# A change to a kernel

A Trainium2 kernel in raw Bass. Each change is traced through the code before it is run; then its result is given, and at the end why.

## The inputs

From the reference program:

~~~python
D_MODEL = 1024
BATCH = 1
SEQ = 512
DEPTH = 2
NSA_HEADS = 8
NSA_GROUPS = 2
NSA_HPG = NSA_HEADS // NSA_GROUPS
NSA_DK = 64
NSA_DV = 64
CMP_BLOCK = 32
CMP_STRIDE = 16
SLC_BLOCK = 64
N_SELECT = 16
WINDOW = 512
MLA_HEADS = 8
MLA_NOPE = 64
MLA_ROPE = 32
MLA_V = 64
MLA_Q_RANK = 384
MLA_KV_RANK = 256
ROPE_THETA = 10000.0
D_FF = 2816
N_MOD = 9
Q_BLOCK = 128
NORM_EPS = 1e-6
IN_SPLITS = (
    NSA_HEADS * NSA_DK,
    NSA_GROUPS * NSA_DK,
    NSA_GROUPS * NSA_DV,
    NSA_GROUPS * NSA_DK,
    NSA_GROUPS * NSA_DV,
    NSA_GROUPS * NSA_DK,
    NSA_GROUPS * NSA_DV,
    3 * NSA_HEADS,
    MLA_Q_RANK,
    MLA_KV_RANK,
    MLA_ROPE,
    2 * D_MODEL,
)
IN_TOTAL = sum(IN_SPLITS)
DEPTH_2 = 1
N_BRANCH = 4
BRANCH_WIDTH = 512
ML_HEADS = 4
ML_DK = 128
ML_DV = 128
FX_HEADS = 4
FX_DH = 128
LRU_WIDTH = 512
LRU_BLOCKS = 8
LRU_BLOCK = 64
CONV_WIDTH = 4
LRU_C = 8.0
GLA_HEADS = 4
GLA_DK = 64
GLA_DV = 128
GLA_RANK = 16
GLA_TAU = 16.0
D_FF_2 = 4 * D_MODEL
CHUNK = 64
def setup_inputs(seed=0):
    out = dict(first_inputs(seed))
    for name, value in second_inputs(seed + 1).items():
        if name != "x":
            out[name + "_2"] = value
    return out
def setup_inputs(seed=0):
    import zlib
    import numpy as np
    out = dict(_drawn_inputs(seed))
    spreads = {}
    factors = {'mla_q_norm': 8.0, 'mla_kv_norm': 3.878, 'fx_qnorm_g_2': 2.933, 'fx_knorm_g_2': 2.751}
    for name, (base, spread) in spreads.items():
        noise = np.random.default_rng([zlib.crc32(name.encode()), seed]).standard_normal(out[name].shape)
        drawn = base * np.exp(spread * noise) if base else spread * noise
        out[name] = __import__('jax').numpy.asarray(drawn.astype(out[name].dtype))
    for name, factor in factors.items():
        out[name] = (out[name] * factor).astype(out[name].dtype)
    return out
~~~

## The kernel

This version passes the check below. Parts that the changes do not touch are left out, as marked.

~~~python
S = 512
DM = 1024
FF1 = 22
FF2 = 32
NRAW = 5
NW = 3
AHEAD = 2
CHUNK_FF = 11
def chunks(n, step):
    return [(a, min(step, n - a)) for a in range(0, n, step)]
def plan():
    t, side = [], []
# ... lines 13 to 17 left out
    def pair(n0, c0, n1, c1):
# ... lines 19 to 112 left out
def columns():
    at, n = {}, 0
# ... lines 115 to 120 left out
        at[name] = (n, w)
        n += w
    return at, n
class Signal:
    def __init__(self, sem):
        self.sem, self.n, self.at, self.counted = sem, 0, {}, False
    def up(self, *keys, frees=None):
        self.n += 1
        for k in keys + ((("free", frees),) if frees else ()):
            if self.counted:
                assert self.at[k] >= self.n, k
            else:
                self.at[k] = self.n
        return self.sem, 1
    def mark(self, key):
        assert not self.counted or self.at[key] == self.n, key
        self.at[key] = self.n
    def now(self):
        return self.sem, self.n
    def __getitem__(self, key):
        return self.sem, self.at[key] if self.counted else 0
class Waits:
    def __init__(self, eng=None):
        self.eng, self.seen = eng, {}
    def wait_ge(self, sem, n):
        if self.seen.get(sem.name, 0) < n:
            self.seen[sem.name] = n
            if self.eng is not None:
                self.eng.wait_ge(sem, n)
class Blank:
# ... lines 151 to 153 left out
    tensor_tensor_reduce = tensor_tensor_scan = tensor_reduce = reduce_sum = tensor_copy = reciprocal = op
    memset = affine_select = dma_start = then_inc = op
class Tiles:
    def __init__(self, todo):
        self.todo, self.i, self.side = todo, 0, []
    def get(self, name, k0, c0):
        t = self.todo[self.i]
        assert (t[0], t[1], t[3]) == (name, k0, c0), (t, name, k0, c0)
        self.i += 1
        return self.i - 1
class Clock:
    def __init__(self, n):
        self.n, self.m, self.k, self.done = n, 0, 0, []
    def step(self):
        at = (self.m, self.k)
        self.k += 1
        if self.k == 4:
            self.done.append(self.m)
            self.m, self.k = self.m + 1, 0
        return at
# ... lines 174 to 191 stand in the diff
    F32, F32R = mybir.dt.float32, mybir.dt.float32r
    ALU, ACT, AX = mybir.AluOpType, mybir.ActivationFunctionType, mybir.AxisListType
    MUL, ADD, SUB, MAX, MIN = ALU.mult, ALU.add, ALU.subtract, ALU.max, ALU.min
    todo = plan()
    cols, ncol = columns()
    slot, before, split = {}, {}, [i for i, t in enumerate(todo) if t[5]]
# ... lines 198 to 203 left out
    def sb(ctx, name, shape, dt=F32):
        return ctx.enter_context(nc.sbuf_tensor(f"s_{name}", shape, dt))
    ps = [top.enter_context(nc.psum_tensor(f"ps{i}", [128, 512], F32)) for i in range(8)]
# ... lines 207 to 213 left out
    acc = sb(top, "acc", [128, 512])
    tmp = [sb(top, f"tmp{i}", [128, 512]) for i in range(4)]
    mod = sb(top, "mod", [128, 144])
    small = sb(top, "small", [128, 96])
    with ExitStack() as c:
        fh = sb(c, "fh", [128, CHUNK_FF, 512], F32R)
        fl = sb(c, "fl", [128, CHUNK_FF, 512], F32R)
        crow = sb(c, "crow", [128, 1024])
        more = sb(c, "more", [128, 512])
# ... lines 223 to 229 stand in the diff
            vc = sb(c1, "vc", [128, 4, 128])
            kc = sb(c1, "kc", [128, 64])
            dist = sb(c1, "dist", [128, 512])
            mq = sb(c1, "mq", [128, 8, 512])
            mk = sb(c1, "mk", [128, 8, 512])
            mv = sb(c1, "mv", [128, 4, 512])
            with ExitStack() as c2:
                qh, ql = sb(c2, "qh", [128, 3, 512], F32R), sb(c2, "ql", [128, 3, 512], F32R)
# ... lines 238 to 246 stand in the diff
        yh, yl = sb(c, "yh", [128, 8, 512], F32R), sb(c, "yl", [128, 8, 512], F32R)
    with ExitStack() as c:
        merged = sb(c, "merged", [128, 8, 512])
        bh, bl = sb(c, "bh", [128, 4, 512], F32R), sb(c, "bl", [128, 4, 512], F32R)
        sg = sb(c, "sg", [128, 8, 512])
# ... lines 252 to 291 left out
    kv = [[mq[:, 2 * i + j, :] for j in range(2)] for i in range(2)]
    hv, hk = mq[0:64, 7, 0:128], mq[:, 7, 128:160]
    hrep, sm = (mq[:, 7, a:a + n].rearrange("p (a b) -> p a b", b=32) for a, n in ((160, 128), (288, 96)))
    bcmp, pc, p5 = (mk[:, 2 * i:2 * i + 2, :].rearrange("p a b -> p (a b)") for i in range(3))
    ckv, rope = oB[:, 0:2, :], oB[:, 2:4, :]
    cq, acc2 = mq[:, 4:7, :], mk[:, 7, :]
    v31 = lambda ap: ap.rearrange("p (h n) -> p h n", n=32)[:, :, 0:31]
# ... lines 299 to 304 stand in the diff
        return wh[slot[i]][:, k * w:(k + 1) * w]
    def w_lo(i, k):
        w = todo[i][4]
        return wl[slot[i]][:, k * w:(k + 1) * w]
    def sem(name):
        return top.enter_context(nc.semaphore(name))
# ... lines 311 to 315 left out
    s_pe, s_act, s_dve, s_pool = (Signal(sem(n)) for n in ("pe_done", "act_done", "dve_done", "pool_done"))
# ... lines 317 to 319 left out
    def table(name):
        return s_table, 16 * tables_at.get(name, 0)
    bank_of = {}
    def bank(g):
        return ps[bank_of[g]]
    stages = [("f10", "g10", "u10", "d10", FF1), ("f20", "g20", "u20", "d20", FF1), ("f11", "g11", "u11", "d11", FF1),
              ("f21", "g21", "u21", "d21", FF1), ("up", "up2", None, "dn2", FF2)]
# ... lines 327 to 333 stand in the diff
        in_bank, gate_now = {}, {}
        def take(g, b=None):
            if b is None:
                b = ring[0][ring[1] % len(ring[0])]
                ring[1] += 1
            last = in_bank.get(b)
            in_bank[b] = g
            bank_of[g] = b
            if last is not None:
                for s in (s_act, s_dve):
                    if ("free", last) in s.at:
                        pe.wait_ge(*s["free", last])
            return ps[b]
        def get(name, k0, c0):
            i = tiles.get(name, k0, c0)
# ... lines 349 to 357 left out
        def three(o, i, k, h, l, first, last):
            TE.matmul(o, w_hi(i, k), h, start=first, stop=False)
            TE.matmul(o, w_lo(i, k), h, start=False, stop=False)
            return TE.matmul(o, w_hi(i, k), l, start=False, stop=last)
        def fm(g, name, nk, c, h, l, key, k0=0, r0=0):
            o = take(g)
            for a, n in chunks(nk, 8):
                i = get(name, k0 + a, c * 128)
                for j in range(n):
                    k = a + j
                    pe.wait_ge(*s_dve[(*key, r0 + k)])
                    ins = three(o[:, :], i, j, h[:, k, :], l[:, k, :], k == 0, k == nk - 1)
                ins.then_inc(*s_pe.up(("w", i), ("ps", g)))
                side()
        def fm_pair(g0, n0, c0, g1, n1, c1, key, tiles2=None):
            i0, i1 = tiles2 or (get(n0, 0, c0 * 128), get(n1, 0, c1 * 128))
# ... lines 374 to 380 left out
        def tm(g, name, nk, w, per, h, l, key):
            os = [take((g, b)) for b in range(4)]
            for k0, n in chunks(nk, per):
                i = get(name, k0, 0)
                for b in range(4):
                    o = os[b][:, 0:w]
                    for j in range(n):
# ... lines 388 to 391 left out
                        ins = TE.matmul(o, h[:, k, sl(b)], w_lo(i, j), start=False, stop=k == nk - 1)
                    done = [("ps", (g, b))] if k0 + n == nk else []
                    if b == 3 or done:
                        ins.then_inc(*s_pe.up(*done, *([("w", i)] if b == 3 else [])))
        def sums(o, at, ap):
            for b in range(4):
                ins = TE.matmul(o[:, at + b:at + b + 1], ap[:, sl(b)], ones[:, 0:1], start=True, stop=True)
            return ins
        def row(g, dg):
            o = take(g)
            for b in range(4):
                pe.wait_ge(*s_dve["diag", g, b])
                ins = TE.matmul(o[:, sl(b)], ones, dg[:, sl(b)], start=True, stop=True)
# ... lines 405 to 411 left out
        def ffn(st, first=None):
# ... lines 413 to 429 left out
        def scores(g, b, q, k, L):
            o = take(("S", g), b)
            TE.matmul(o[:, 0:L], q, k, start=True, stop=True).then_inc(*s_pe.up(("ps", ("S", g))))
        def turn(g, b, p, L):
            o = take(("T", g), b)
            pe.wait_ge(*s_dve["p", g])
            for j in range(L // 128):
                ins = TE.transpose(o[:, sl(j)], p[:, sl(j)], ident)
            ins.then_inc(*s_pe.up(("ps", ("T", g))))
        def mix(l):
# ... lines 440 to 449 left out
            for j8 in range(4):
                t = [get(f"c1{n}{l}", 0, j8 * 1024) for n in "kv"]
                for jj in range(8):
                    j = 8 * j8 + jj
                    for i in range(2):
                        pe.wait_ge(*s_dve["kv", st, i])
                        src = kv[i][j // 16].rearrange("p (n s) -> p n s", s=16)[:, j // 16:j // 16 + 31, j % 16]
                        ins = TE.matmul(o[32 * i:32 * i + 31, 0:128], src, raw[t[i] % NRAW][:, sl(jj)], start=j == 0, stop=j == 31)
                ins.then_inc(*s_pe.up(("raw", t[0]), ("raw", t[1]), *([("ps", ("c1", st))] if j8 == 3 else [])))
# ... lines 459 to 463 left out
            TE.transpose(o[:, 0:64], hv, ident[0:64, 0:64]).then_inc(*s_pe.up(("ps", ("hT", st))))
            down(1)
            i = get(f"c2{l}", 0, 0)
            o = take(("c2", st))
            pe.wait_ge(*s_dve["hk", st])
            TE.matmul(o[:, 0:31], raw[i % NRAW][:, 0:128], hk[:, 0:31], start=True, stop=True)
            TE.matmul(o[:, 128:256], mq[:, 7, 160:288], raw[i % NRAW][:, 128:256], start=True, stop=True).then_inc(*s_pe.up(("raw", i), ("ps", ("c2", st))))
            down(2)
            pe.wait_ge(*s_act["q", st, 3])
            pe.wait_ge(*s_dve["vc", st])
            for i in range(4):
                o = take(("cs", st, i))
                for hh in range(4):
                    ins = TE.matmul(o[:, 64 * hh:64 * hh + 64], oA[:, hh, sl(i)], kc[:], start=True, stop=True)
                ins.then_inc(*s_pe.up(("ps", ("cs", st, i))))
            down(3)
            down(4)
            o = take(("ms2", st, 0))
            pe.wait_ge(*s_pool["cq", st, 2])
            sums(o, 0, acc)
            pe.wait_ge(*s_pool["ckv", st, 4])
            sums(o, 4, acc2).then_inc(*s_pe.up(("ps", ("ms2", st, 0))))
            o = take(("ms2", st, 1))
# ... lines 487 to 490 left out
            for i in range(4):
                o = take(("pT", st, i))
                pe.wait_ge(*s_pool["p5", st])
                for g in range(2):
                    ins = TE.transpose(o[:, sl(g)], p5[:, 256 * i + 128 * g:256 * i + 128 * g + 128], ident)
                ins.then_inc(*s_pe.up(("ps", ("pT", st, i))))
            for h in range(8):
                fm(("uq", st, h), f"uq{l}", 3, h, qh, ql, ("cq", st))
                if h == 2:
                    row(("rk", st), acc)
            for i in range(4):
                fm(("uk", st, i), f"uk{l}", 2, i, ch, cl, ("ckv", st))
# ... lines 503 to 541 stand in the diff
                for x_, h_, l_ in (("A", oAh, oAl), ("B", oBh, oBl)):
                    fm(("g" + x_, st, m), f"g{x_}{l}", 8, m, uh, ul, ("u", st))
                    fm(("w" + x_, st, m), f"w{x_.lower()}{l}", 4, m, h_, l_, ("o" + x_, st))
            for m in range(8):
                fm(("wo", st, m), f"wo{l}", 8, m, yh, yl, ("y", st))
            s_pe.mark(("end", st))
        def gate(c, b):
            m, k = c.step()
            g = ("zg", c.n, m)
            if k == 0:
                gate_now["at"] = (take(g, b), get("zg", 0, 128 * (8 * c.n + m)))
            o, i = gate_now["at"]
            three(o[:, :], i, 2 * k, uh[:, 2 * k, :], ul[:, 2 * k, :], k == 0, False)
            ins = three(o[:, :], i, 2 * k + 1, uh[:, 2 * k + 1, :], ul[:, 2 * k + 1, :], False, k == 3)
            if k == 3:
                ins.then_inc(*s_pe.up(("w", i), ("ps", g)))
# ... lines 558 to 563 left out
        def head_norm(br, sq, c):
            fill(c, 4)
            o = take(("hs", br))
            for h in range(4):
                pe.wait_ge(*s_pool["hsq", br, h])
                ins = sums(o, 4 * h, sq[:, h, :])
            ins.then_inc(*s_pe.up(("ps", ("hs", br))))
# ... lines 571 to 581 left out
        def second():
# ... lines 583 to 591 left out
            for j in range(4):
                ins = TE.transpose(o[:, 4 * j:4 * j + 4], lai[:, sl(j)], ident[0:4, 0:4])
            ins.then_inc(*s_pe.up(("ps", ("acol",))))
            for h in range(4):
# ... lines 596 to 598 left out
                TE.matmul(mb[:], sel, lmx[:], start=True, stop=True).then_inc(*s_pe.up(("ps", ("mb", h))))
                pe.wait_ge(*s_dve["fmx"])
                TE.matmul(eb[:], sel, lfm[:], start=True, stop=True).then_inc(*s_pe.up(("ps", ("eb", h))))
# ... lines 602 to 623 left out
            for i in range(8):
                pe.wait_ge(*s_pool["xsq", i])
                ins = sums(o, 4 * i, xsq[:, i, :])
# ... lines 627 to 636 left out
            for j in range(4):
                ins = TE.transpose(o[:, 4 * j:4 * j + 4], ffx[32:36, sl(j)], ident[32:36, 32:36])
# ... lines 639 to 645 left out
            for t in range(16 + 6):
# ... lines 647 to 651 left out
                if 0 <= t - 6 < 16:
# ... lines 653 to 657 left out
                    for j in range(i + 1):
                        ins = TE.matmul(bank(("xo", h))[:, sl(i)], xv[:, j, sl(h)], xT[n % 3][:, sl(j)], start=j == 0, stop=j == i)
# ... lines 660 to 692 left out
            for i in range(2):
                o = take(("kT", i))
                pe.wait_ge(*s_dve["kd", i])
                for j in range(4):
                    ins = TE.transpose(o[:, sl(j)], ghs[:, 2 + i, sl(j)], ident)
# ... lines 698 to 700 left out
            for i in range(2):
                pe.wait_ge(*s_act["kdT", i])
                os = [take(("ds", i, p)) for p in range(2)]
                for n in range(7):
                    p0 = 64 * (n % 2)
                    for g in range(2):
                        h = 2 * i + g
                        ins = TE.matmul(os[n % 2][64 * g:64 * g + 64, sl(n // 2)], gE[p0:p0 + 64, i, 128 * (n // 2) + 64 * g:128 * (n // 2) + 64 * g + 64],
# ... lines 709 to 711 left out
            for h in range(4):
# ... lines 713 to 715 left out
                for j in range(4):
                    ins = TE.matmul(o[:, sl(j)], gqk[p0:p0 + 64, 2 + i, sl(j)], gqk[p0:p0 + 64, i, sl(j)], start=True, stop=True)
# ... lines 718 to 722 left out
                for j in range(4):
                    TE.matmul(o[:, sl(j)], gv[:, j, sl(h)], tmp[h][:, sl(j)], start=True, stop=False)
                    for n in (2 * j, 2 * j + 1):
                        ins = TE.matmul(o[:, 64 * n:64 * n + 64], gst[p0:p0 + 64, i, n, :], gqk[p0:p0 + 64, i, 64 * n:64 * n + 64],
# ... lines 727 to 766 left out
    def scalar_engine(act, SC):
        tiles = Tiles(todo)
        rounded = [0]
        def get(name, k0, c0, ahead=AHEAD):
# ... lines 771 to 798 left out
        def copy(g, dst, src, key, scale=1.0):
            act.wait_ge(*s_pe["ps", g])
            SC.activation(dst, src, ACT.Copy, scale=scale).then_inc(*s_act.up(key, frees=g))
        def apply(st, n, dst, scale, shift=None, before_k=None):
# ... lines 803 to 817 left out
        def ffn(st, after, first=False):
            _, g, u, d, nf = stages[st]
            tiles.side = list(ADA.get(st, []))
            for a0, n in chunks(nf, CHUNK_FF):
                for j in range(n):
# ... lines 823 to 838 left out
                    SC.activation(fh[:, j, :], s[:], ACT.Copy).then_inc(*s_act.up(("hh", st, jj)))
                for m in range(8):
                    fm(d, n, m, a0, st)
                    if a0 + n == nf and st == "f21":
                        act.wait_ge(*s_dve["x", after, m])
                        if m == 0:
                            SC.activation(more[:], x[:, 0, :], ACT.Square, scale=col("fin")).then_inc(*s_act.up(("fin", 0)))
                        elif m < 7:
                            if m > 2:
                                act.wait_ge(*s_pool["fin", m - 2])
                            SC.activation(tmp[2 + m % 2][:], x[:, m, :], ACT.Square, scale=col("fin", m)).then_inc(*s_act.up(("fin", m)))
            if after:
                square(after, 7, tmp[1])
            if st == "f21":
                act.wait_ge(*s_pool["fin", 5])
                SC.activation(tmp[3][:], x[:, 7, :], ACT.Square, scale=col("fin", 7)).then_inc(*s_act.up("tail fin"))
# ... lines 855 to 860 left out
        def exps(st, n, u, P, F):
            p = P[n % 4]
            L = 128 * u + 128
            act.wait_ge(*s_dve["s", (st, n)])
            SC.activation(p[:, 0:L], p[:, 0:L], ACT.Exp, bias=few(F, n, 0), scale=-1.0, accum_out=few(F, n, 1)).then_inc(*s_act.up(("e", (st, n))))
        def turned(st, n, u, T):
            L = 128 * u + 128
            act.wait_ge(*s_pe["ps", ("T", (st, n))])
            if n > 2:
                act.wait_ge(*s_pe["pv", (st, n - 3)])
            SC.activation(T[n % 3][:, 0:L], bank(("T", (st, n)))[:, 0:L], ACT.Copy).then_inc(*s_act.up(("pt", (st, n)), frees=("T", (st, n))))
        def mix(l):
            st = f"m{l}"
            fm_pair(f"inA{l}", 0, f"inA{l}", 1)
            for i in range(4):
                if i > 1:
                    fm(f"inA{l}", 8, i)
                copy(("q", st, i), oA[:, i, :], bank(("q", st, i))[:], ("q", st, i), -0.125)
            fm(f"inA{l}", 8, 4)
# ... lines 880 to 887 stand in the diff
            act.wait_ge(*s_pe["ps", ("c1", st)])
            act.wait_ge(*s_pool["z1", st])
            for i in range(2):
                SC.activation(hv[32 * i:32 * i + 31, :], bank(("c1", st))[32 * i:32 * i + 31, 0:128], ACT.Gelu_apprx_tanh).then_inc(
                    *s_act.up(("hv", st), frees=("c1", st)))
            def down(i):
                fm(f"inB{l}", 8, i)
                copy(("dn", st, i), cq[:, i, :] if i < 3 else ckv[:, i - 3, :], bank(("dn", st, i))[:], ("dn", st, i))
            down(0)
            down(1)
            get(f"c2{l}", 0, 0)
            down(2)
            act.wait_ge(*s_dve["pc", st])
            SC.activation(v31(pc), v31(pc), ACT.Exp, scale=-1.0).then_inc(*s_act.up(("pc", st)))
# ... lines 902 to 904 left out
            for b in range(4):
                act.wait_ge(*s_pe["ps", (("inT", st), b)])
                SC.activation(vt[:, b, :], bank((("inT", st), b))[:, 0:256], ACT.Copy).then_inc(*s_act.up(("vt", st)))
                SC.activation(gt[:, b, :], bank((("inT", st), b))[:, 256:280], ACT.Tanh, scale=0.5).then_inc(*s_act.up(("gt", st), frees=(("inT", st), b)))
            apply(("cq", st), 3, qh, lambda k: col(f"qn{l}", k))
            fm(f"inB{l}", 8, 5)
            for i in range(4):
                copy(("pT", st, i), pcT[:, i, :, :].rearrange("p g n -> p (g n)"), bank(("pT", st, i))[:, 0:256], ("pcT", st))
            for h in range(8):
                fm(f"uq{l}", 3, h)
                copy(("uq", st, h), mq[0:64, h, :], bank(("uq", st, h))[0:64, :], ("mq", st, h), -(96.0 ** -0.5))
                if h == 4:
                    apply(("ckv", st), 2, ch, lambda k: col(f"kvn{l}", k))
                for h2 in {5: (1, 2), 6: (3, 4), 7: (5, 6, 7)}.get(h, ()):
                    act.wait_ge(*s_dve["mk0", st])
                    SC.activation(mk[64:96, h2, :], mk[64:96, 0, :], ACT.Copy).then_inc(*s_act.up(("mkr", st)))
            for i in range(4):
                fm(f"uk{l}", 2, i)
                copy(("uk", st, i), mk[0:64, 2 * i, :], bank(("uk", st, i))[0:64, :], ("mk", st))
            tm(f"uv{l}", 2, 2)
# ... lines 925 to 940 stand in the diff
            for k in range(4):
                for kind, o, h in (("nsa", oA, oAh), ("mla", oB, oBh)):
                    act.wait_ge(*s_act["o", st, kind, k])
                    SC.activation(h[:, k, :], o[:, k, :], ACT.Copy).then_inc(*s_act.up(("oh", st, kind, k)))
            for m in range(8):
                for b, (x_, w_) in enumerate((("gA", "wa"), ("gB", "wb"))):
# ... lines 947 to 950 left out
                    SC.activation(tmp[(2 * m + b) % 4][:], bank((x_, st, m))[:], ACT.Tanh, scale=0.5).then_inc(*s_act.up((x_, st, m), frees=(x_, st, m)))
                    fm(f"{w_}{l}", 4, m)
                act.wait_ge(*s_dve["ysum", st, m])
                SC.activation(yh[:, m, :], tmp[2 * m % 4][:], ACT.Copy).then_inc(*s_act.up(("yh", st, m)))
# ... lines 955 to 961 left out
        def feature(g, name, i, dst, bias, key, func=ACT.Identity, scale=1.0):
            fm(name, 8, i)
            act.wait_ge(*s_pe["ps", g])
            SC.activation(dst, bank(g)[:], func, bias=bias, scale=scale).then_inc(*s_act.up(key, frees=g))
        def log_sigmoid(t, src, wait, key):
# ... lines 967 to 969 left out
            SC.activation(t, t, ACT.Exp, scale=-1.0).then_inc(*s_act.up((key, "exp")))
            act.wait_ge(*s_act.now())
            SC.activation(t, t, ACT.Ln, bias=1.0).then_inc(*s_act.up((key, "ln")))
        def settle(c):
            for m in c.settled():
# ... lines 975 to 979 left out
                SC.activation(sg[:, m, :], bank(g)[:], ACT.Tanh, bias=bgh[:, i:i + 1], scale=0.5).then_inc(*s_act.up(g, frees=g))
# ... lines 981 to 992 left out
        def head_norm(br, hs, c):
# ... lines 994 to 999 left out
            for h in range(4):
                act.wait_ge(*s_dve["hn", br, h])
                SC.activation(bh[:, h, :], hs[:, h, :], ACT.Copy).then_inc(*s_act.up(("yh", br, h)))
# ... lines 1003 to 1206 left out
    def vector_engine(dve, V):
        tiles = Tiles(todo)
        rest = [0]
        def get(name, k0, c0, ahead=AHEAD):
# ... lines 1211 to 1219 left out
        def ada(st, l, g, k, ahead=AHEAD):
# ... lines 1221 to 1262 left out
        def apply(st, key, src, n, g, dst_h, dst_l, before_k=None):
# ... lines 1264 to 1278 left out
        def ffn(st, after, first=False):
# ... lines 1280 to 1310 left out
        def soft(st, n, bias, P, F):
            L = bias.shape[-1]
            dve.wait_ge(*s_pe["ps", ("S", (st, n))])
            if n > 3:
                dve.wait_ge(*s_pe["ps", ("T", (st, n - 4))])
            V.tensor_tensor_reduce(P[n % 4][:, 0:L], bank(("S", (st, n)))[:, 0:L], bias, 1.0, 3.0e38, ADD, MIN, few(F, n, 0)).then_inc(
                *s_dve.up(("s", (st, n)), frees=("S", (st, n))))
        def scaled(st, n, u, gate, P, F):
            p = P[n % 4]
            L = 128 * u + 128
            dve.wait_ge(*s_act["e", (st, n)])
            V.tensor_scalar(few(F, n, 2), few(F, n, 1), 1.0, None, MAX).then_inc(*s_dve.up(("max", (st, n))))
            dve.wait_ge(*s_dve.now())
            V.reciprocal(few(F, n, 3), few(F, n, 2)).then_inc(*s_dve.up(("rec", (st, n))))
            dve.wait_ge(*s_dve.now())
            if gate is None:
                V.tensor_scalar(p[:, 0:L], p[:, 0:L], few(F, n, 3), None, MUL).then_inc(*s_dve.up(("p", (st, n))))
            else:
                V.tensor_scalar(p[:, 0:L], p[:, 0:L], few(F, n, 3), gate, MUL, MUL).then_inc(*s_dve.up(("p", (st, n))))
        def mix(l):
# ... lines 1331 to 1334 left out
            for i in range(2):
                fm(f"inA{l}", 8, 4 + i)
                g = ("kv", st, i)
                dve.wait_ge(*s_pe["ps", g])
                for j in range(2):
                    pe_ = col(f"pe{'kv'[i]}{l}", 16 * j, 16).unsqueeze(1).broadcast_to([128, 32, 16])
                    V.tensor_tensor(kv[i][j].rearrange("p (n s) -> p n s", s=16), bank(g)[:].rearrange("p (n s) -> p n s", s=16), pe_, ADD).then_inc(
# ... lines 1342 to 1351 stand in the diff
            def down(i):
                fm(f"inB{l}", 8, i)
            down(0)
            dve.wait_ge(*s_pe["ps", ("hT", st)])
# ... lines 1356 to 1360 left out
            get(f"c2{l}", 0, 0)
            g = ("c2", st)
# ... lines 1363 to 1365 left out
            for r in range(4):
                V.tensor_copy(vc[32 * r:32 * r + 32, r, :], bank(g)[32 * r:32 * r + 32, 128:256]).then_inc(*s_dve.up(("vc", st), frees=g))
            down(2)
            dve.wait_ge(*table(f"bcmp {st}"))
# ... lines 1370 to 1375 left out
            pv = v31(pc)
            m, s, r = (sm[:, j, :] for j in range(3))
            dve.wait_ge(*s_dve.now())
            V.tensor_reduce(m, pv, AX.X, MIN).then_inc(*s_dve.up(("pc", st, "min")))
            dve.wait_ge(*s_dve.now())
            V.tensor_scalar(m, m, 1.0e20, None, MIN).then_inc(*s_dve.up(("pc", st, "finite")))
            dve.wait_ge(*s_dve.now())
            V.tensor_tensor(pv, pv, m.unsqueeze(2).broadcast_to([128, 32, 31]), SUB).then_inc(*s_dve.up(("pc", st)))
            dve.wait_ge(*s_act["pc", st])
            V.reduce_sum(s, pv, AX.X).then_inc(*s_dve.up(("pc", st, "sum")))
            dve.wait_ge(*s_dve.now())
            V.tensor_scalar(s, s, 1.0, None, MAX).then_inc(*s_dve.up(("pc", st, "max")))
            dve.wait_ge(*s_dve.now())
            V.reciprocal(r, s).then_inc(*s_dve.up(("pc", st, "rec")))
# ... lines 1390 to 1398 left out
            dve.wait_ge(*s_act["gt", st])
            V.tensor_scalar(gt[:], gt[:], 0.5, 0.5, MUL, ADD).then_inc(*s_dve.up(("gt", st)))
            dve.wait_ge(*s_dve.now())
            for hh in range(4):
                for g in range(2):
                    rv = r.rearrange("p (i h) -> p i h", h=8)[:, :, 2 * hh + g]
                    V.tensor_tensor(rv, rv, gt[:, :, 3 * (4 * g + hh)], MUL).then_inc(*s_dve.up(("pc", st, "gate")))
            dve.wait_ge(*s_dve.now())
            V.tensor_tensor(pv, pv, r.unsqueeze(2).broadcast_to([128, 32, 31]), MUL).then_inc(*s_dve.up(("pc", st, "scaled")))
# ... lines 1408 to 1410 left out
            def turn(dst, g, j, key, on_pool):
                n = turns[0]
                turns[0] += 1
                t0, t1 = tmp[2 * (n % 2)], tmp[2 * (n % 2) + 1]
                dve.wait_ge(*s_pe["ps", g])
                dve.wait_ge(*table(f"rope {st}"))
                if n > 1:
                    dve.wait_ge(*s_pool["turned", st, n - 2])
                if n == 6:
                    dve.wait_ge(*s_dve["ckv", st, 1])
                V.tensor_tensor(t0[64:96, :], bank(g)[64:96, :], rope[64:96, j, :], MUL).then_inc(*s_dve.up(("turn", st, n)))
                V.tensor_tensor(t1[64:96, :], bank(g)[96:128, :], rope[96:128, j, :], MUL).then_inc(*s_dve.up(("turn", st, n), frees=g))
                if not on_pool:
                    dve.wait_ge(*s_dve.now())
                    dve.wait_ge(*s_pe["ps", ("pT", st, 3)])
                    V.tensor_tensor(dst, t0[64:96, :], t1[64:96, :], ADD).then_inc(*s_dve.up(key, ("added", st, n)))
            dve.wait_ge(*s_pool["rstd", ("ckv", st)])
            diag(("rk", st), acc, 36)
            for h in range(8):
                fm(f"uq{l}", 3, h)
                turn(mq[64:96, h, :], ("uq", st, h), 0, ("mq", st), h % 4 < 3)
                if h == 2:
                    turn(mk[64:96, 0, :], ("dn", st, 5), 1, ("mk0", st), False)
                if h == 4:
                    dve.wait_ge(*s_dve["added", st, 4])
                    apply(("ckv", st), ("ckv", st), ckv, 2, ("rk", st), ch, cl)
            for i in range(4):
                fm(f"uk{l}", 2, i)
                g = ("uk", st, i)
                dve.wait_ge(*s_pe["ps", g])
                V.tensor_copy(mk[0:64, 2 * i + 1, :], bank(g)[64:128, :]).then_inc(*s_dve.up(("mk", st), frees=g))
# ... lines 1442 to 1462 stand in the diff
            for k in range(4):
                low(oAl[:, k, :], oA[:, k, :], oAh[:, k, :], s_act["oh", st, "nsa", k], ("oA", st, k))
                low(oBl[:, k, :], oB[:, k, :], oBh[:, k, :], s_act["oh", st, "mla", k], ("oB", st, k))
            for m in range(8):
# ... lines 1467 to 1500 left out
        def tokens(name, key, bt, v, out):
            tm(name, 8, 2)
            dve.wait_ge(*table(f"btok {name}"))
# ... lines 1504 to 1555 left out
        def second():
# ... lines 1557 to 1625 left out
            for t in range(16 + 6):
                if 0 <= t - 4 < 16:
                    scaled("fx", t - 4, (t - 4) % 4, None, xP, xfew)
                if 0 <= t - 1 < 16:
                    h, i = (t - 1) // 4, (t - 1) % 4
                    b, L = xsq[:, 4, 0:128 * i + 128], 128 * i + 128
# ... lines 1632 to 1806 left out
    def pool_engine(pool, PO):
        def rstd(key, wait, at, n):
            pool.wait_ge(*wait)
            half = col("half", 0, 4)
            for j in range(n // 4):
                a = at + 4 * j
                PO.tensor_tensor(small[:, 32 + a:36 + a], small[:, a:a + 4], half, ALU.pow).then_inc(*s_pool.up(("rstd", key)))
        def squares(st, fin=False):
            for m in range(7):
                pool.wait_ge(*s_dve["x", st, m])
                if m == 0:
                    PO.tensor_tensor(acc[:], x[:, 0, :], x[:, 0, :], MUL).then_inc(*s_pool.up(("sq", st, 0)))
                    continue
                t = tmp[m % 2]
                PO.tensor_tensor(t[:], x[:, m, :], x[:, m, :], MUL).then_inc(*s_pool.up(("sq1", st, m)))
                pool.wait_ge(*s_pool.now())
                PO.tensor_tensor(acc[:], acc[:], t[:], ADD).then_inc(*s_pool.up(("sq", st, m), ("sq", st)))
                if fin:
                    pool.wait_ge(*s_act["fin", m])
                    PO.tensor_tensor(more[:], more[:], tmp[2 + m % 2][:], ADD).then_inc(*s_pool.up(("fin", m), "sq fin"))
        def barrier(sec):
            s_pool.mark(("end", sec))
            pool.wait_ge(*s_pe["end", sec])
            pool.wait_ge(*s_act["end", sec])
# ... lines 1831 to 1837 stand in the diff
            PO.memset(hv, 0.0).then_inc(*s_pool.up(("z1", st)))
            PO.memset(pc, 0.0).then_inc(*s_pool.up(("zp", st)))
            for i in range(3):
                pool.wait_ge(*s_act["dn", st, i])
                if i == 0:
                    PO.tensor_tensor(acc[:], cq[:, 0, :], cq[:, 0, :], MUL).then_inc(*s_pool.up(("cq", st, 0)))
                    continue
                t = tmp[i % 2]
                PO.tensor_tensor(t[:], cq[:, i, :], cq[:, i, :], MUL).then_inc(*s_pool.up(("cq1", st, i)))
                pool.wait_ge(*s_pool.now())
                PO.tensor_tensor(acc[:], acc[:], t[:], ADD).then_inc(*s_pool.up(("cq", st, i)))
            for i, t in ((3, acc2), (4, tmp[3][:])):
                pool.wait_ge(*s_act["dn", st, i])
                PO.tensor_tensor(t, ckv[:, i - 3, :], ckv[:, i - 3, :], MUL).then_inc(*s_pool.up(("ckv", st, i)))
# ... lines 1852 to 1854 left out
            pool.wait_ge(*s_dve["pc", st, "scaled"])
            for g in range(2):
                for i in range(4):
                    PO.tensor_copy(p5v[:, i, g, :, :], pc.rearrange("p (i h g n) -> p i h g n", i=4, h=4, g=2)[:, i, :, g, :]).then_inc(*s_pool.up(("p5", st)))
            n = 0
            pool.wait_ge(*s_pe["ps", ("pT", st, 3)])
            for h in range(8):
                t0, t1 = tmp[2 * (n % 2)], tmp[2 * (n % 2) + 1]
                if h % 4 < 3:
                    pool.wait_ge(*s_dve["turn", st, n])
                    PO.tensor_tensor(mq[64:96, h, :], t0[64:96, :], t1[64:96, :], ADD).then_inc(*s_pool.up(("turned", st, n), ("mq", st)))
                else:
                    s_pool.mark(("turned", st, n))
                n += 1
# ... lines 1869 to 1874 stand in the diff
            for h in range(4):
                pool.wait_ge(*wait(h))
                PO.tensor_tensor((lqk[:, 4:8, :] if br == 0 else gqk)[:, h, :], hs[:, h, :], hs[:, h, :], MUL).then_inc(*s_pool.up(("hsq", br, h)))
            rstd(("h", br), s_dve["mean", "h", br], 0, 16)
        def second():
            pool.wait_ge(*s_act["rowcopy"])
            for k in range(8):
                pool.wait_ge(*s_act["fx", k])
                PO.tensor_tensor(x[:, k, :], x[:, k, :], acc[:], MUL).then_inc(*s_pool.up(("fx", k)))
            for h in range(4):
                for j in range(4):
                    pool.wait_ge(*s_act["lE", h, j])
                    PO.affine_select(out=lE[j][:, 0:128], in_=lE[j][:, 0:128], compare_op=ALU.is_ge, fill=0.0, base=0, pattern=[[1, 128]],
# ... lines 1888 to 1890 left out
            for i in range(8):
                pool.wait_ge(*s_act["xqk", i])
                PO.tensor_tensor(xsq[:, i, :], xqk[:, i, :], xqk[:, i, :], MUL).then_inc(*s_pool.up(("xsq", i)))
# ... lines 1894 to 1900 left out
        for k in range(1, 5):
            pool.wait_ge(*s_act["sq0", k])
            PO.tensor_tensor(acc[:], acc[:], tmp[k - 1][:], ADD).then_inc(*s_pool.up(("sq0", k), ("sq", "f10")))
# ... lines 1904 to 1920 left out
    def sync_engine(sp, SY):
        at = [0, 0]
# ... lines 1923 to 1925 left out
        def upto(name, more=7):
            while at[0] < min(starts[name] + more if name else len(todo), len(todo)):
                i = at[0]
                name_, k0, nk, c0, w, parts = todo[i]
                n, off, last = nk * w, at[1], i - NRAW
# ... lines 1931 to 1976 left out
    for engine in (tensor_engine, scalar_engine, vector_engine, pool_engine, sync_engine):
# ... lines 1978 to 1997 left out
def tables():
# ... lines 1999 to 2003 left out
    dist = np.where(rel <= 0, rel, f(-1.0e30)).astype(f)
    mask = np.where(rel <= 0, f(0), f(1.0e30)).astype(f)
    slope = (f(2.0) ** (-np.arange(1, 9))).astype(f)
# ... lines 2007 to 2021 left out
    return {"dist": dist, "mask": mask, "bcmp": bcmp, "rope": rope.reshape(128, 1024), "cmask": np.tile(cm, (1, 4))}
def arrange(x):
# ... lines 2024 to 2037 left out
    for l in range(2):
# ... lines 2039 to 2042 left out
        kc, vc, ks, vs, kw, vw = (w[:, 512 + 128 * i:640 + 128 * i] for i in range(6))
# ... lines 2044 to 2057 left out
    at, pieces, bias = 0, {}, {}
# ... lines 2059 to 2084 left out
    for name, k0, nk, c0, w, _ in todo:
# ... lines 2086 to 2132 left out
~~~

## The check

Each version is built for the chip and then run in the instruction-level simulator with its race detector on. The run must end, and the outputs must be finite and agree with the reference within bounds. A version can fail by a data race, a semaphore race, a deadlock, NaN or inf, wrong values, a read of memory that it has not written, or a refusal by the build. The simulator fills memory that was never written with NaN and refuses most reads of bytes that still belong to an earlier tile.

## Change 1, to the kernel above

~~~diff
--- before.py
+++ after.py
@@ -174,18 +174,9 @@
     def settled(self):
         out, self.done = self.done, []
         return out
-def attention_units():
-    u = []
-    for hh in range(4):
-        for i in range(4):
-            for br in range(2):
-                for g in range(2):
-                    u.append(("nsa", hh, i, br, g))
-    for j in range(4):
-        for i in range(4):
-            for h in (2 * j, 2 * j + 1):
-                u.append(("mla", h, i, 0, h % 2))
-    return u
+def attention_pairs():
+    u = [("nsa", hh, i, br) for hh in range(4) for i in range(4) for br in range(2)]
+    return u + [("mla", j, i, 0) for j in range(4) for i in range(4)]
 def program(nc, A, OUT):
     from concourse import mybir
     from contextlib import ExitStack
@@ -223,7 +214,7 @@
     with ExitStack() as c:
         oA, oB = sb(c, "oA", [128, 4, 512]), sb(c, "oB", [128, 4, 512])
         with ExitStack() as c1:
-            kk = sb(c1, "kk", [128, 2, 2, 512])
+            kk = sb(c1, "kk", [128, 2, 512])
             vt = sb(c1, "vt", [128, 4, 256])
             gt = sb(c1, "gt", [128, 4, 24])
             pcT = sb(c1, "pcT", [128, 4, 2, 128])
@@ -238,9 +229,9 @@
                 ch, cl = sb(c2, "ch", [128, 2, 512], F32R), sb(c2, "cl", [128, 2, 512], F32R)
             with ExitStack() as c2:
                 mmask = sb(c2, "mmask", [128, 512])
-                slope = [sb(c2, f"slope{i}", [128, 512]) for i in range(2)]
-                mP = [sb(c2, f"mP{i}", [128, 512]) for i in range(4)]
-                mT = [sb(c2, f"mT{i}", [128, 512]) for i in range(3)]
+                slope = [sb(c2, f"slope{i}", [128, 512]) for i in range(2)] + [tmp[2], tmp[3]]
+                mP = [sb(c2, f"mP{i}", [128, 512]) for i in range(4)] + [tmp[0], tmp[1]]
+                mT = [sb(c2, f"mT{i}", [128, 512]) for i in range(3)] + [acc]
                 mfew = sb(c2, "mfew", [128, 24])
         oAh, oAl = sb(c, "oAh", [128, 4, 512], F32R), sb(c, "oAl", [128, 4, 512], F32R)
         oBh, oBl = sb(c, "oBh", [128, 4, 512], F32R), sb(c, "oBl", [128, 4, 512], F32R)
@@ -299,6 +290,7 @@
     SLOPE = [2.0 ** -(h + 1) for h in range(8)]
     b64 = lambda ap: ap.rearrange("p (n s) -> p n s", s=64)
     sl = lambda b: slice(128 * b, 128 * b + 128)
+    two = lambda n, j: mfew[:, 8 * (n // 2 % 3) + 2 * j + n % 2:8 * (n // 2 % 3) + 2 * j + n % 2 + 1]
     few = lambda t, u, j: t[:, 4 * (u % 6) + j:4 * (u % 6) + j + 1]
     def w_hi(i, k):
         w = todo[i][4]
@@ -327,7 +319,7 @@
     stages = {s[0]: s for s in stages}
     MOD = {"f10": 0, "m0": 24, "f20": 48, "f11": 72, "m1": 96, "f21": 120}
     ADA = {"f10": [("ada0", g, k) for g in range(2, 9) for k in range(8)], "f20": [("ada1", g, k) for g in range(9) for k in range(8)]}
-    units = attention_units()
+    pairs = attention_pairs()
     def tensor_engine(pe, TE):
         tiles = Tiles(todo)
         ring = [list(range(8)), 0]
@@ -503,39 +495,47 @@
             tm(("uv", st), f"uv{l}", 2, 512, 2, ch, cl, ("ckv", st))
             s_pe.mark(("latent", st))
             pe.wait_ge(*s_act["kk", st])
-            pe.wait_ge(*s_dve["kk", st])
             pe.wait_ge(*s_act["vt", st])
             pe.wait_ge(*s_act["pcT", st])
-            for t in range(len(units) + 6):
-                if t < len(units):
-                    kind, h, i, br, g = units[t]
+            for t in range(len(pairs) + 3):
+                if t < len(pairs):
+                    kind, h, i, br = pairs[t]
                     L = 128 * i + 128
-                    if kind == "nsa":
-                        scores((st, t), t % 3, oA[:, h, sl(i)], kk[:, br, g, 0:L], L)
-                    else:
+                    if t == 32:
                         pe.wait_ge(*s_act["mk", st])
                         pe.wait_ge(*s_dve["mk", st])
                         pe.wait_ge(*s_dve["mq", st])
                         pe.wait_ge(*s_pool["mq", st])
                         pe.wait_ge(*s_act["mv", st])
-                        scores((st, t), t % 3, mq[0:96, h, sl(i)], mk[0:96, h, 0:L], L)
-                if 0 <= t - 4 < len(units):
-                    turn((st, t - 4), 3 + (t - 4) % 3, mP[(t - 4) % 4], 128 * units[t - 4][2] + 128)
-                if 0 <= t - 6 < len(units):
-                    n = t - 6
-                    kind, h, i, br, g = units[n]
-                    pair = ("o", st, kind, h if kind == "nsa" else h // 2)
-                    if g == 0 and i == 0 and br == 0:
-                        take(pair, 6 + (h if kind == "nsa" else h // 2) % 2)
-                    o = bank(pair)[64 * g:64 * g + 64, sl(i)]
+                    o = [take(("S", (st, 2 * t + g)), 2 * (t % 2) + g) for g in range(2)]
+                    for g in range(2):
+                        if kind == "nsa":
+                            q, k = oA[64 * g:64 * g + 64, h, sl(i)], kk[64 * g:64 * g + 64, br, 0:L]
+                        else:
+                            q, k = mq[0:96, 2 * h + g, sl(i)], mk[0:96, 2 * h + g, 0:L]
+                        TE.matmul(o[g][:, 0:L], q, k, start=True, stop=True).then_inc(*s_pe.up(("ps", ("S", (st, 2 * t + g)))))
+                if 0 <= t - 2 < len(pairs):
+                    for n in (2 * t - 4, 2 * t - 3):
+                        turn((st, n), 4 + n % 2, mP[n % 6], 128 * pairs[t - 2][2] + 128)
+                if 0 <= t - 3 < len(pairs):
+                    n = 2 * t - 6
+                    kind, h, i, br = pairs[t - 3]
+                    both = ("o", st, kind, h)
+                    if i == 0 and br == 0:
+                        take(both, 6 + h % 2)
+                    o = [bank(both)[64 * g:64 * g + 64, sl(i)] for g in range(2)]
                     if kind == "nsa" and br == 0:
-                        TE.matmul(o, vc[:, h, 64 * g:64 * g + 64], pcT[:, i, g, :], start=True, stop=False)
-                    pe.wait_ge(*s_act["pt", (st, n)])
+                        for g in range(2):
+                            TE.matmul(o[g], vc[:, h, 64 * g:64 * g + 64], pcT[:, i, g, :], start=True, stop=False)
                     for j in range(i + 1):
-                        v = vt[:, j, 128 * br + 64 * g:128 * br + 64 * g + 64] if kind == "nsa" else mv[:, j, 64 * h:64 * h + 64]
-                        ins = TE.matmul(o, v, mT[n % 3][:, sl(j)], start=kind == "mla" and j == 0, stop=j == i and (kind == "mla" or br == 1))
-                    last = g == 1 and i == 3 and (kind == "mla" or br == 1)
-                    ins.then_inc(*s_pe.up(("pv", (st, n)), *([("ps", pair)] if last else [])))
+                        for g in range(2):
+                            pe.wait_ge(*s_act["pt", (st, n + g)])
+                            at = 128 * br + 64 * g if kind == "nsa" else 128 * h + 64 * g
+                            v = (vt if kind == "nsa" else mv)[:, j, at:at + 64]
+                            ins = TE.matmul(o[g], v, mT[(n + g) % 4][:, sl(j)], start=kind == "mla" and j == 0, stop=j == i and (kind == "mla" or br == 1))
+                            if j == i:
+                                last = g == 1 and i == 3 and (kind == "mla" or br == 1)
+                                ins.then_inc(*s_pe.up(("pv", (st, n + g)), *([("ps", both)] if last else [])))
             s_pe.mark(("attend", st))
             ring[1] = 0
             for m in range(8):
@@ -880,8 +880,7 @@
             fm(f"inA{l}", 8, 5)
             for i in range(2):
                 fm(f"inA{l}", 8, 6 + i)
-                act.wait_ge(*s_pool["zk", st])
-                copy(("kk", st, i), kk[0:64, i, 0, :], bank(("kk", st, i))[0:64, :], ("kk", st))
+                copy(("kk", st, i), kk[:, i, :], bank(("kk", st, i))[:], ("kk", st))
             for j8 in range(4):
                 for n in "kv":
                     get(f"c1{n}{l}", 0, j8 * 1024)
@@ -925,16 +924,24 @@
             for b in range(4):
                 copy((("uv", st), b), mv[:, b, :], bank((("uv", st), b))[:], ("mv", st))
             act.wait_ge(*s_pe["latent", st])
-            for t in range(len(units) + 6):
-                if 0 <= t - 4 < len(units):
-                    turned(st, t - 4, units[t - 4][2], mT)
-                if 0 <= t - 1 < len(units):
-                    exps(st, t - 1, units[t - 1][2], mP, mfew)
-                if 0 <= t - 6 < len(units):
-                    kind, h, i, br, g = units[t - 6]
-                    if g == 1 and i == 3 and (kind == "mla" or br == 1):
-                        j, o = (h, oA) if kind == "nsa" else (h // 2, oB)
-                        copy(("o", st, kind, j), o[:, j, :], bank(("o", st, kind, j))[:], ("o", st, kind, j))
+            for t in range(len(pairs) + 3):
+                if 0 <= t - 1 < len(pairs):
+                    L = 128 * pairs[t - 1][2] + 128
+                    for n in (2 * t - 2, 2 * t - 1):
+                        p = mP[n % 6]
+                        act.wait_ge(*s_dve["s", (st, n)])
+                        SC.activation(p[:, 0:L], p[:, 0:L], ACT.Exp, bias=two(n, 0), scale=-1.0, accum_out=two(n, 1)).then_inc(*s_act.up(("e", (st, n))))
+                if 0 <= t - 2 < len(pairs):
+                    L = 128 * pairs[t - 2][2] + 128
+                    for n in (2 * t - 4, 2 * t - 3):
+                        act.wait_ge(*s_pe["ps", ("T", (st, n))])
+                        if n > 3:
+                            act.wait_ge(*s_pe["pv", (st, n - 4)])
+                        SC.activation(mT[n % 4][:, 0:L], bank(("T", (st, n)))[:, 0:L], ACT.Copy).then_inc(*s_act.up(("pt", (st, n)), frees=("T", (st, n))))
+                if 0 <= t - 3 < len(pairs):
+                    kind, h, i, br = pairs[t - 3]
+                    if i == 3 and (kind == "mla" or br == 1):
+                        copy(("o", st, kind, h), (oA if kind == "nsa" else oB)[:, h, :], bank(("o", st, kind, h))[:], ("o", st, kind, h))
             s_act.mark(("attend", st))
             act.wait_ge(*s_pe["attend", st])
             act.wait_ge(*s_dve["attend", st])
@@ -1342,10 +1349,6 @@
                         *s_dve.up(g, frees=g))
             for i in range(2):
                 fm(f"inA{l}", 8, 6 + i)
-                g = ("kk", st, i)
-                dve.wait_ge(*s_pe["ps", g])
-                dve.wait_ge(*s_pool["zk", st])
-                V.tensor_copy(kk[64:128, i, 1, :], bank(g)[64:128, :]).then_inc(*s_dve.up(("kk", st), frees=g))
             for j8 in range(4):
                 for n in "kv":
                     get(f"c1{n}{l}", 0, j8 * 1024)
@@ -1442,21 +1445,42 @@
             tm(f"uv{l}", 2, 2)
             dve.wait_ge(*s_pe["latent", st])
             dve.wait_ge(*table(f"dist {st}"))
-            for t in range(len(units) + 6):
-                if 0 <= t - 4 < len(units):
-                    kind, h, i, br, g = units[t - 4]
-                    k = 4 * g + h
-                    scaled(st, t - 4, i, gt[:, i, 3 * k + 1 + br:3 * k + 2 + br] if kind == "nsa" else None, mP, mfew)
-                if 0 <= t - 1 < len(units):
-                    kind, h, i, br, g = units[t - 1]
-                    if kind == "nsa":
-                        if i == 0 and br == 0:
-                            V.tensor_scalar(slope[g][:], dist[:], -SLOPE[4 * g + h], None, MUL).then_inc(*s_dve.up(("slope", st, h, g)))
-                        dve.wait_ge(*s_dve["slope", st, h, g])
-                        soft(st, t - 1, slope[g][:, 384 - 128 * i:512], mP, mfew)
-                    else:
-                        dve.wait_ge(*table(f"mask {st}"))
-                        soft(st, t - 1, mmask[:, 384 - 128 * i:512], mP, mfew)
+            for t in range(len(pairs) + 1):
+                if t < len(pairs):
+                    kind, h, i, br = pairs[t]
+                    L = 128 * i + 128
+                    for g in range(2):
+                        n = 2 * t + g
+                        if kind == "nsa":
+                            dve.wait_ge(*s_pool["slope", st, h, g])
+                            bias = slope[2 * (h % 2) + g][:, 384 - 128 * i:512]
+                        else:
+                            dve.wait_ge(*table(f"mask {st}"))
+                            bias = mmask[:, 384 - 128 * i:512]
+                        dve.wait_ge(*s_pe["ps", ("S", (st, n))])
+                        if n > 5:
+                            dve.wait_ge(*s_pe["ps", ("T", (st, n - 6))])
+                        else:
+                            dve.wait_ge(*s_pool["turned", st, 7])
+                        V.tensor_tensor_reduce(mP[n % 6][:, 0:L], bank(("S", (st, n)))[:, 0:L], bias, 1.0, 3.0e38, ADD, MIN, two(n, 0)).then_inc(
+                            *s_dve.up(("s", (st, n)), *([("slope used", st, h)] if kind == "nsa" else []), frees=("S", (st, n))))
+                if t > 0:
+                    kind, h, i, br = pairs[t - 1]
+                    L = 128 * i + 128
+                    n = 2 * t - 2
+                    c0 = 8 * (t - 1) % 24
+                    dve.wait_ge(*s_act["e", (st, n + 1)])
+                    V.tensor_scalar(mfew[:, c0 + 4:c0 + 6], mfew[:, c0 + 2:c0 + 4], 1.0, None, MAX).then_inc(*s_dve.up(("max", (st, n))))
+                    dve.wait_ge(*s_dve.now())
+                    V.reciprocal(mfew[:, c0 + 6:c0 + 8], mfew[:, c0 + 4:c0 + 6]).then_inc(*s_dve.up(("rec", (st, n))))
+                    dve.wait_ge(*s_dve.now())
+                    for g in range(2):
+                        p = mP[(n + g) % 6]
+                        if kind == "nsa":
+                            k = 3 * (4 * g + h) + 1 + br
+                            V.tensor_scalar(p[:, 0:L], p[:, 0:L], two(n + g, 3), gt[:, i, k:k + 1], MUL, MUL).then_inc(*s_dve.up(("p", (st, n + g))))
+                        else:
+                            V.tensor_scalar(p[:, 0:L], p[:, 0:L], two(n + g, 3), None, MUL).then_inc(*s_dve.up(("p", (st, n + g))))
             s_dve.mark(("attend", st))
             dve.wait_ge(*s_pe["attend", st])
             dve.wait_ge(*s_act["attend", st])
@@ -1831,7 +1855,6 @@
             pool.wait_ge(*s_dve["end", sec])
         def mix(l):
             st = f"m{l}"
-            PO.memset(kk[:], 0.0).then_inc(*s_pool.up(("zk", st)))
             PO.memset(kc[:], 0.0).then_inc(*s_pool.up(("z1", st)))
             PO.memset(vc[:], 0.0).then_inc(*s_pool.up(("z1", st)))
             PO.memset(hrep, 0.0).then_inc(*s_pool.up(("z1", st)))
@@ -1869,6 +1892,14 @@
                 if h == 2:
                     s_pool.mark(("turned", st, n))
                     n += 1
+            pool.wait_ge(*table(f"dist {st}"))
+            pool.wait_ge(*s_pe["latent", st])
+            pool.wait_ge(*s_dve["added", st, 8])
+            for h in range(4):
+                for g in range(2):
+                    if h > 1:
+                        pool.wait_ge(*s_dve["slope used", st, h - 2])
+                    PO.tensor_scalar(slope[2 * (h % 2) + g][:], dist[:], -SLOPE[4 * g + h], None, MUL).then_inc(*s_pool.up(("slope", st, h, g)))
             squares(f"f2{l}")
             barrier(st)
         def head_norm(br, hs, wait):
~~~

### Trace

1. Hunks in order.
- `attention_pairs`: 32 nsa pairs, 16 mla pairs; unit n = 2t+g.
- `kk` shrinks to [128,2,512].
- `slope` gains tmp[2], tmp[3]; `mP` gains tmp[0], tmp[1]; `mT` gains `acc`.
- `two(n,j)`: new index into `mfew`.
- `units` renamed `pairs`.
- PE loop: S banks 2(t%2)+g, T banks 4+n%2, output banks 6+h%2; nsa scores at K=64; the `s_dve["kk"]` wait goes.
- ACT: full-bank `kk` copy, `zk` wait goes.
- ACT loop: exp of pair t-1, T copy of t-2, output copy of t-3.
- DVE: `kk` copy removed.
- DVE loop: reduce of pair t, scale of pair t-1.
- Pool: `kk` memset removed.
- Pool: slope computation moved here.

2. `kk`. ACT now writes `kk[:, i, :]` on all 128 partitions, so no zero fill is needed. Group g keys sit at partitions 64g..64g+63, as do the queries `oA[64g:64g+64, h, ...]`; both operands start at 0 or 64. The old zero padding selected the same products. PE still waits `s_act["kk", st]`, and `copy` frees the bank. The key `zk` has no printed user left. Do removed waits matter? DVE loses a wait on ("ps",("kk",..)) but touches neither that bank nor `kk`. Pool's next memset (`kc`) had no wait before it either, since the removed line carried none.

3. Row tiles. The Trainium skill, PSUM — Partial Sum Buffer, says different row tiles must not write one bank at once. The two score matmuls use banks 2(t%2) and 2(t%2)+1: distinct. A later transpose goes to 4 or 5. PV matmuls have K=128 and write partitions 0-63 and 64-127 of one bank, which are column tiles in different quadrants; the start flag clears only its own quadrants. For nsa i=0: start on g0, start on g1, then br0 and br1 accumulate; i=1 starts only after br1 of i=0 has stopped. For mla, start at j==0 for each g. `mv` offset 128h+64g = 64(2h+g), the old head index.

4. Indices of `mfew`. n=0: columns 0,2,4,6 for j=0..3; n=1: 1,3,5,7; n=4: 16+2j; n=95: 47%3=2, 16+2j+1 ≤ 23. `c0 = 8*(t-1) % 24` parses as (8(t-1))%24 = 8((t-1)%3), and n//2 = t-1. Max reads c0+2:c0+4 (j=1), reciprocal writes c0+6:c0+8 (j=3): consistent. Reuse after three pairs: the reduce of pair t overwrites the bias read by exp of t-3; DVE waited `s_act["e"]` of pair t-2 at trip t-1. ACT's `accum_out` for pair t overwrites what the max of pair t-3 read; ACT waits `s_dve["s"]` of pair t, a later count.

5. Deadlock? PE trip t needs: S free of pair t-2 (DVE trip t-2), `p` of t-2 (DVE trip t-1), T free of t-3 (ACT trip t-1), `pt` of t-3 (ACT trip t-1). ACT trip t needs `s` of t-1 (DVE trip t-1), T of t-2 (PE trip t, before PV), `pv` n-4, pair t-4 (PE trip t-1), and the output of PE trip t. DVE trip t needs S of t (first thing in PE trip t), T of pair t-3 (PE trip t-1), `e` of t-1 (first in ACT trip t). No cycle forms. Last trip t=50: PE and ACT handle pair 47; DVE ends at t=48 scaling pair 47. Pool h=2 waits `slope used` h=0 (pairs 0-7), needed by DVE at t=16; h=3 waits pairs 8-15, needed at t=24. The keys "turned" 7 and "added" 8 exist: Pool's n runs 0,1,2,(3 marked),4 marked,5,6,7,8 marked; DVE adds at n=3,4,8.

6. `mP` ring of 6. The reduce of n waits T of n-6, which covers the transpose read. For n ≤ 5 it waits `s_pool["turned", st, 7]`. mP[4], mP[5] are tmp[0], tmp[1]. Pool's last read of those is n=6 (h=5), covered. DVE's own n=8 turn wrote tmp[0], tmp[1] and the ADD read them, with no printed wait on "added" 8 before the first loop trip. The write to tmp[0] is at t=2; at trip 1 DVE runs `dve.wait_ge(*s_dve.now())` after the max, which covers all earlier DVE work. From t=48 back, PE's last transposes are ahead of `s_pe["attend"]`.

7. `slope[2]`, `slope[3]` = tmp[2], tmp[3], written by Pool at h=1. Earlier users: DVE writes at turn 7, below "added" 8 in count, which Pool waits. Pool's own read at turn 7 (`t0, t1 = tmp[2], tmp[3]`, h=6) is on the same engine. Is it ordered? Pool has no self-wait. It waits `s_pe["latent"]`: the uk matmuls wait DVE ("ckv", ..), earlier than turn 7. Did any chain pass through Pool's turn 7? DVE waits `turned` n-2, at most 6, before turn 8. So "added" 8 covers Pool's turn 6 only. The read at turn 7 is on partitions 64-95, and the write covers all partitions. The Trainium skill, GPSIMD Engine Reference, says core k serves its own 16 partitions of every instruction in FIFO order; read and later write of partitions 64-95 fall to the same cores, with two slope instructions between them. On hardware that is ordered; how the detector treats a same-engine write after read the Trainium skill does not say. This is a residual risk.

8. `slope[0]`, `slope[1]` alias `qh/ql/ch/cl` space; Pool waits `s_pe["latent"]`, after their last PE read, whose matmuls waited the DVE writes. Reuse at h=2 waits `slope used`, keyed to the last reduce of that head. `dist` is covered by the table wait. Operands are SBUF only, legal for Pool.

9. `mT[3]` = `acc`, first written by ACT at n=3. Last reader is `row(("rk", st), acc)` on PE, before "latent", which ACT waits. Ring of 4: waits `pv` n-4.

10. After the loop Pool runs `squares(f"f2{l}")`, writing `acc`, tmp[0], tmp[1] behind `s_dve["x", st, m]`, produced after the wo matmuls, hence after attention. ACT's tanh into tmp follows waits on PE and DVE "attend". Pool's slope writes to tmp[2], tmp[3] are ordered before that through DVE's `slope` wait.

11. Output copy into `oA[:, h, :]`: last q read of head h is at pair 8h+7, before its PV; bank reuse at h+2 is gated by `take`. At the nsa-to-mla switch, mla 0 takes bank 6 after nsa 2 is freed. Two PSUM readers: DVE on banks 0-3, ACT on 4-7, disjoint. `oB` aliases `ckv` and `rope`, last read before "latent" chain, and written in the loop only in mla. Space falls by 4 KiB per partition.

12. Weighing. No certain fault appears: counts, keys, banks and indices agree. The riskiest new access is Pool's write of tmp[2], tmp[3] after its own turn-7 read, closed only by per-core order; the cross-engine side is closed by `pool.wait_ge(*s_dve["added", st, 8])`. The forecast is a pass, with a data race as the likeliest alternative.

Verdict before the run: it passes the check (chance of passing: 66 in 100).

### Result

The version failed with a data race.

~~~text
RaceCondition: Serialization hazard (Pool instruction with Q7 core 0 reading SBUF partitions 64-79 then Pool instruction with Q7 core 4 reading SBUF partitions 64-79): the earlier instruction is Pool instruction #52 and engine Pool is only synchronized with Pool instructions through #51 when the current instruction issues; two Q7 cores both reading, or both writing, the same 16 SBUF partitions at the same time can corrupt data and hang the Pool engine (seen on trn2 hardware). Make the Pool engine wait for the earlier instruction's completion before it issues the current one.
Earlier instruction:
I-28159 :  PL TensorTensor wait:S[dve_done]>=321 out=[dt.float32@s_mq_set+265216:[[4096, 32], [1, 512]]] in=[dt.float32@s_tmp2_set+32768:[[512, 32], [1, 512]], dt.float32@s_tmp3_set+32768:[[512, 32], [1, 512]]] op=AluOpType.add  update:S[pool_done]++1
Current instruction:
I-28163 :  PL TensorScalarPtr wait:S[dve_done]>=324 out=[dt.float32@s_slope0_set:[[512, 128], [1, 512]]] in=[dt.float32@s_dist_set:[[512, 128], [1, 512]], -0.5] op0=AluOpType.mult reverse0=False op1=AluOpType.bypass reverse1=False apply_transpose=False is_tensor_scalar_addr=False is_scalar_tensor_tensor=False is_tensor_tensor_scan=False negate_second_output=False  update:S[pool_done]++1
~~~

## Trying a fix

The message pairs two Pool instructions. The earlier, I-28159, #52, waits `dve_done` 321 and adds tmp2 and tmp3 on partitions 64-95: the `turned` 7 addition at h=6. Its cores are counted from partition 64, so core 0 reads 64-79. The current one, I-28163, waits 324 and reads all of `dist` with factor -0.5: the first slope, h=0, g=0, where core 4 reads 64-79. Count 324 is "added" 8, two turn products and one sum after 321; DVE's turn 8 required Pool only to `turned` 6, hence #51. Step 7 saw turn 7 uncovered, but its claim of the same cores is false. The moved slope loop set this off. Pool must wait for its own turn 7 once before the loop; the later slopes all start at partition 0.

~~~diff
--- before.py
+++ after.py
@@ -1896,4 +1896,5 @@
             pool.wait_ge(*s_pe["latent", st])
             pool.wait_ge(*s_dve["added", st, 8])
+            pool.wait_ge(*s_pool.now())
             for h in range(4):
                 for g in range(2):
~~~

`s_pool.now()` at this point is the count of the h=6 addition, since h=7 only marks its key. The first slope then issues after #52 has completed, which also orders the later overwrite of tmp[2] and tmp[3]. The wait adds no increment, changes no count and needs no other engine once turn 7 has issued, so it brings no deadlock. The remaining risk is a second fault in the new attention loops that this stop hid; a pass is likely. Chance of passing: 88 in 100.

The patched version passed the check.

The run confirms that the stop is gone and that no second fault showed in the new loops; the patched version was not run on a chip. The added wait cures the fault at the one place where it occurs. It undoes nothing of the change. The printed lines show no other place to mend.

## Why change 1 failed

Two Pool instructions that both read, or both write, the same 16 SBUF partitions through different Q7 cores need a wait on the earlier one's completion before the later one issues, whatever the tensors. The rule in this form comes from the message. The Trainium skill, GPSIMD Engine Reference, agrees that consecutive Pool instructions do not order the cores. The message reports corruption and hangs seen on trn2.

Before the change, the next Pool work was `squares`, behind `s_dve["x", st, m]`, likely ordered after the addition through `pe.wait_ge(*s_pool["mq", st])`.

The trace in hindsight. Step 7 stood at the right place: it found "Pool has no self-wait" and "covers Pool's turn 6 only". It then closed with "read and later write of partitions 64-95 fall to the same cores" and "On hardware that is ordered", which took a fixed core map as valid for an operand starting at partition 64. The step also tested only the writes to tmp[2] and tmp[3], which come after two other slope instructions, not the direct neighbour. The printed `t0[64:96, :]` followed by `dist[:]` with no `s_pool.now()` between them showed the pair. Step 12 repeated "closed only by per-core order" and still forecast a pass. Step 11's "Space falls by 4 KiB" holds: only `kk` shrinks, and the entries added to `slope`, `mP` and `mT` are existing tensors. In the patched version the same added wait also covers the concern over tmp[2] and tmp[3].

To carry over. When a change puts a Pool instruction after another Pool instruction that may still be running, count the cores from each operand's start partition. If different cores both read, or both write, the same 16 partitions, or one reads what another wrote, check for a wait on the earlier instruction's completion, direct or through another engine's chain counted to the exact increment, even if the two share no tensor.
